# A change to a kernel

A Trainium2 kernel in Tile. Each change is traced through the code before it is run; then its result is given, and at the end why.

## The inputs

From the reference program:

~~~python
D_MODEL = 1024
BATCH = 1
SEQ = 256
DEPTH = 2
N_A_LAYERS = DEPTH // 2
N_B_LAYERS = DEPTH - N_A_LAYERS
N_META = 16
EPS = 1e-6
NEG_INF = -1e30
D_FF = 2816
GLA_HEADS = 4
GLA_DK = D_MODEL // 2 // GLA_HEADS
GLA_DV = D_MODEL // GLA_HEADS
GLA_QK = GLA_HEADS * GLA_DK
GLA_V = GLA_HEADS * GLA_DV
GLA_RANK = 16
GLA_TAU = 16.0
GLA_IN = 2 * GLA_QK + 2 * GLA_V + GLA_RANK
CHUNK = 64
N_Q_HEADS = 16
N_KV_HEADS = 4
HEAD_DIM = 64
GROUP = N_Q_HEADS // N_KV_HEADS
WINDOW = 128
ROT_DIM = HEAD_DIM // 4
ROPE_THETA = 500000.0
DEPTH_2 = 1
HG_HEADS = 4
HG_DK = 128
HG_DV = 128
HG_KEY_WIDTH = HG_HEADS * HG_DK
HG_WIDTH = HG_HEADS * HG_DV
HG_CHUNK = 64
MB_HEADS = 8
MB_DH = 64
MB_WIDTH = MB_HEADS * MB_DH
MB_BLOCK = 256
MB_TOPK = 3
MB_QCHUNK = 16
REL_BUCKETS = 32
REL_MAX_DIST = 128
N_GROUPS = 4
EXPERTS_PER_GROUP = 8
N_EXPERTS = N_GROUPS * EXPERTS_PER_GROUP
TOP_K = 2
EXPERT_HIDDEN = 512
MOE_BLOCK = 128
DN_ALPHA = (2.0 * DEPTH_2) ** 0.25
DN_BETA = (8.0 * DEPTH_2) ** -0.25
def setup_inputs(seed=0):
    out = dict(first_inputs(seed))
    for name, value in second_inputs(seed + 1).items():
        if name != "x":
            out[name + "_2"] = value
    return out
def setup_inputs(seed=0):
    import zlib
    import numpy as np
    out = dict(_drawn_inputs(seed))
    spreads = {}
    factors = {'gla_norm': 2.706,
     'kv_norm': 3.182,
     'swa_sinks': 8.0,
     'b_in_2': 8.0,
     'lb_logits_2': 7.995,
     'hg_norm_g_2': 3.565,
     'rel_bias_2': 3.22,
     'b_group_2': 38.335,
     'b_expert_2': 24.197,
     'ln2_b_2': 2.809}
    for name, (base, spread) in spreads.items():
        noise = np.random.default_rng([zlib.crc32(name.encode()), seed]).standard_normal(out[name].shape)
        drawn = base * np.exp(spread * noise) if base else spread * noise
        out[name] = __import__('jax').numpy.asarray(drawn.astype(out[name].dtype))
    for name, factor in factors.items():
        out[name] = (out[name] * factor).astype(out[name].dtype)
    return out
~~~

## The kernel

This version passes the check below. Parts that the changes do not touch are left out, as marked.

~~~python
import itertools
import math
from contextlib import ExitStack, contextmanager
import numpy as np
import concourse.bass as bass
import concourse.tile as tile
from concourse import mybir
F32 = mybir.dt.float32
F32R = mybir.dt.float32r
AF = mybir.ActivationFunctionType
ALU = mybir.AluOpType
AX = mybir.AxisListType.X
PSUM = bass.MemoryType.PSUM
P = 128
D = 1024
KT = D // P
NM = 16
S = 256
L = NM + S
DFF = 2816
NF = DFF // P
EPS = 1e-6
CH = 2048
HALF = 1024
NEG = -1e30
NE = 32
CAP = 64
ALPHA = 2.0 ** 0.25
CUTS = ((0, NM), (NM, P), (NM + P, P))
NATIVE = ((("gu", 1),), (("gu", 1),))
# ... lines 31 to 52 stand in the diff
    (3, 3): (3,), (3, 4): (4,), (3, 5): (5,), (3, 6): (6,), (3, 7): (7,),
}
class Weights:
    def __init__(self, raw, n):
        self.raw, self.n, self.parts = raw, n, {}
    def __call__(self, c, n):
        hi, lo = self.parts[c // HALF]
        c %= HALF
        return hi[:, c : c + n], lo[:, c : c + n]
class ExpertWeights:
    def __init__(self, net):
        self.net = net
        self.pieces = []
        for e in range(NE + 1):
            if e < NE:
# ... lines 68 to 88 stand in the diff
                kind, e, k = self.pieces[2 * n]
# ... lines 90 to 96 stand in the diff
            return k in FIRST
        return (kind, k) in NATIVE[e % 2]
    def splits(self, most=99, later=None):
        net = self.net
        while most and self.nsplit < len(self.pieces):
            i = self.nsplit
            if self.live >= (len(net.pairs) if i < len(self.pieces) - END else ROOM):
                return
            self.nsplit += 1
            if self.native(i):
                continue
            ring = net.pairs[net.half % len(net.pairs)]
            net.half += 1
            hi = ring.tile([P, HALF], F32R, tag="whi", name="whi")
            lo = ring.tile([P, HALF], F32R, tag="wlo", name="wlo")
            w = self.chunks[i // 2]
            src = w.raw[:, i % 2 * D : i % 2 * D + D]
            w.parts[i % 2] = (hi, lo)
            self.live += 1
            most -= 1
            if later is None:
                net.split(hi, lo, src)
                self.used(i)
            else:
                net.nc.scalar.copy(hi, src)
                later.append((i, lo, src, hi.bitcast(F32)))
    def low(self, i, lo, src, hi):
        self.net.TT(lo, src, hi, op=ALU.subtract)
        self.used(i)
    def used(self, i):
        self.left[i // 2] -= 1
        self.loads()
    def product(self, i, pss, xs, first, last, js=(0, 1)):
        mmul = self.net.mmul
        chunk = self.chunks[i // 2]
        if self.native(i):
            for j in js:
                c = i % 2 * D + j * 512
                wj = chunk.raw[:, c : c + 512]
                mmul(pss[j], xs.bitcast(F32), wj, start=first, stop=last)
            if 1 in js:
                self.used(i)
            return
        hi, lo = chunk.parts[i % 2]
        for part in (0, 1):
            for j in js:
                sl = slice(j * 512, j * 512 + 512)
                w = (hi, lo)[part][:, sl]
                mmul(pss[j], xs, w, start=first and not part, stop=last and part == 1)
        self.live -= 1 in js
class Feed:
    def __init__(self, net, ps, acc, T, gain, nxt, nT, ahead, split):
        self.net, self.T, self.nT, self.nxt, self.gain = net, T, nT, nxt, gain
# ... lines 150 to 153 left out
        net.mmul(pn, net.ones, acc, start=True, stop=False)
        net.mmul(pn, net.ones, last, start=False, stop=True)
# ... lines 156 to 168 left out
    def update(self, k):
        net, T = self.net, self.T
        if k:
            t = net.t(T)
            net.TT(t, net.y[:, k, :T], self.r, op=ALU.mult)
            self.add(k, t)
    def add(self, k, t):
        net, T = self.net, self.T
# ... lines 177 to 179 left out
        src = net.h[:, k, L - self.nT :]
# ... lines 181 to 183 left out
        net.act(hi, src, AF.Copy, scale=net.gains[:, self.nxt, k : k + 1])
        self.sq.append(net.square(src, self.nT))
    def low(self, k):
        net = self.net
        hi, lo = net.xh[:, k, : self.nT].bitcast(F32), net.xl[:, k, : self.nT]
        src = net.h[:, k, L - self.nT :]
# ... lines 190 to 193 left out
        net.stt(lo, src, g, hi, op0=ALU.mult, op1=ALU.subtract)
    def lead(self, get, ntile, x, T):
        net, ws = self.net, self.ahead
        pss = [net.mm()[:, :T] for _ in range(4)]
        pn = None if self.nxt is None else net.ax("ps_sum")[:, :T]
        def product(k, part):
            for i, j in ((0, 0), (1, 0)) if part == 0 else ((0, 1),):
                for m in range(4):
                    w = ws[m // 2]((k * 2 + m % 2) * P, P)[i]
# ... lines 203 to 209 left out
        for k in range(KT):
            self.update(k)
# ... lines 212 to 231 left out
        net.order.close()
        return pss
class Lead:
    def __init__(self, net, W, x, T):
        self.net, self.W, self.x, self.T, self.q = net, W, x, T, 0
    def step(self, q):
        net, T = self.net, self.T
        if not q:
            self.pss = [net.mm()[:, :T] for _ in range(4)]
            self.ws = [net.weights(self.W[c]) for c in range(2)]
        xq = (self.x[0][:, q, :T], self.x[1][:, q, :T])
        for m in range(4):
            w = self.ws[m // 2]((q * 2 + m % 2) * P, P)
            net.mm3(self.pss[m], w, xq, q == 0, q == KT - 1)
        self.q = q + 1
class Net:
    def __init__(self, nc, tc, A, ctx):
# ... lines 249 to 254 left out
        self.ordered = ctx.enter_context(ExitStack())
        pool = lambda name, bufs: ctx.enter_context(tc.tile_pool(name=name, bufs=bufs))
        self.const = pool("const", 1)
        self.raw = pool("raw", RAW)
        self.whl = pool("whl", WHL)
        self.yp = pool("yp", 1)
        self.xs = pool("xs", 1)
        self.xh = self.xs.tile([P, KT, L], F32R, tag="xh", name="xh")
        self.xl = self.xs.tile([P, KT, L], F32R, tag="xl", name="xl")
        self.pairs, self.half = [self.whl], 0
    @contextmanager
    def dense_pools(self):
        with ExitStack() as st:
            pool = lambda **k: st.enter_context(self.tc.tile_pool(**k))
            self.xp = pool(name="xp", bufs=1)
            self.h = self.xp.tile([P, KT, L], F32, name="h")
            self.tmp = pool(name="tmp", bufs=2)
            self.pmm = pool(name="pmm", bufs=5, space=PSUM)
            self.pax = pool(name="pax", bufs=3, space=PSUM)
            yield
    def consts(self, pool, names, temp=None):
        for k in names:
            ap = self.A[k]
            shape = list(ap.shape)
            if k.startswith("mask_b"):
                n = shape[1] * shape[2]
                raw = (temp or self.raw).tile([P, n if temp else CH], F32, tag="raw", name="raw_mask")[:, :n]
                self.nc.gpsimd.dma_start(raw, ap)
                t = pool.tile(shape, mybir.dt.uint8, name="c_" + k)
                self.V.tensor_copy(t, raw.rearrange("p (l t) -> p l t", t=P))
            else:
                t = pool.tile(shape, F32, name="c_" + k)
                self.nc.gpsimd.dma_start(t, ap)
            self.c[k] = t
    def mm(self, name="mm"):
        return self.pmm.tile([P, 512], F32, tag="mm", name=name)
    def ax(self, name="ax"):
        return self.pax.tile([P, 512], F32, tag="ax", name=name)
    def t(self, n, bufs=7):
        return self.tmp.tile([P, L], F32, tag="t", name="t", bufs=bufs)[:, :n]
    def work(self, n, tag):
        bufs = 1 if tag == "rstd" else 2
        return self.tmp.tile([P, L], F32, tag=tag, name=tag, bufs=bufs)[:, :n]
    def keep_warm(self, n, after=None, bank=None):
        x = self.ones if after is None else after[:, :P]
        ps = (bank or self.ax)("warm")[:, :P]
        for _ in range(n):
            self.mmul(ps, self.ones, x, start=True, stop=True)
    def ln_exp(self, after):
        with self.tc.issue_after(after.ins):
            self.nc.scalar.preload_act_table_set("natural_log_exp_and_others")
# ... lines 306 to 313 stand in the diff
    def split_hi(self, w, i):
        src = w.raw[:, i * HALF : i * HALF + HALF]
        hi = self.whl.tile([P, HALF], F32R, tag="whi", name="whi")
        lo = self.whl.tile([P, HALF], F32R, tag="wlo", name="wlo")
        self.nc.scalar.copy(hi, src)
        w.parts[i] = (hi, lo)
        return lambda: self.TT(lo, src, hi.bitcast(F32), op=ALU.subtract)
    def split_weights(self, w):
        with ExitStack() as st:
            if self.guard:
                self.guard[0] -= 1
                for ins in self.guard[1:]:
                    st.enter_context(self.tc.issue_after(ins.ins))
                if not self.guard[0]:
                    self.guard = None
            for i in range(2):
                if i not in w.parts:
                    self.split_hi(w, i)()
        return w
    def weights(self, ap):
        return self.split_weights(self.load(ap))
    def mm3(self, ps, w, x, start, stop):
        self.mmul(ps, w[0], x[0], start=start, stop=False)
        self.mmul(ps, w[0], x[1], start=False, stop=False)
        self.mmul(ps, w[1], x[0], start=False, stop=stop)
    def rstd(self, parts, T, n, eps_tile, tag="rstd"):
        ps = self.ax("ps_sum")[:, :T]
        for i, p in enumerate(parts):
            self.mmul(ps, self.ones, p, start=i == 0, stop=i == len(parts) - 1)
        return self.rstd_of(ps, T, n, eps_tile, tag)
    def rstd_of(self, ps, T, n, eps_tile, tag, then=None, use=None, guard=0):
        s, r0, w, a = (self.t(T) for _ in range(4))
        self.act(s, ps, AF.Ln, bias=eps_tile, scale=1.0 / n)
        first = self.act(r0, s, AF.Exp, scale=-0.5)
        self.V.tensor_scalar(
            w, ps, -0.5 / n, self.mhalf_eps[id(eps_tile)], op0=ALU.mult, op1=ALU.add
        )
        if then:
            then()
        self.TT(a, r0, r0, op=ALU.mult)
        if use:
            use(r0, None)
        self.TT(a, a, w, op=ALU.mult)
        if use:
            use(r0, a)
        r = self.work(T, tag)
        last = self.stt(r, a, 1.5, r0, op0=ALU.add, op1=ALU.mult)
        if guard:
            self.guard = [guard, first, last]
# ... lines 363 to 367 left out
    def add_sq(self, acc, src, T, first):
        if first:
            self.act(acc, src, AF.Square)
        else:
            sq = self.square(src, T)
            self.TT(acc, acc, sq, op=ALU.add)
# ... lines 374 to 376 left out
    def tiles(self, get, nk, ntile, x, T, evac, lead=False, first=None, then=None, early=False):
        ps = {}
        if self.feed:
            feed, self.feed = self.feed, None
            given = dict(enumerate(feed.ahead))
            ps = dict(enumerate(feed.lead(get, ntile, x, T)))
            if first:
                first()
# ... lines 385 to 392 left out
        def step(w, i, m, k):
# ... lines 394 to 397 left out
            if k == nk - 1:
                if first and m == 0:
                    first()
                evac(m, ps[m])
        c = fed
        if lead:
            ws = [get(0), get(1)]
            for k in range(nk):
                for m in range(4):
                    step(ws[m // 2], m % 2, m, k)
# ... lines 408 to 410 left out
        for c in range(c, ntile // 2):
            w = w or given.get(c) or get(c)
            now, w = w, None
            if c + 1 < ntile // 2 and early:
                w = get(c + 1)
# ... lines 416 to 423 left out
    def linear_tok(self, W, x, evac):
        pss = [self.mm("pt0"), self.mm("pt1")]
        for c in range(2):
            w = self.weights(W[c])
# ... lines 428 to 439 left out
        src = self.h[:, k, L - T :]
# ... lines 441 to 445 left out
        self.act(hi, src, AF.Copy, scale=g)
        self.stt(lo, src, g, hi.bitcast(F32), op0=ALU.mult, op1=ALU.subtract)
    def sum_sq(self, T):
        acc = self.work(T, "acc")
        for k in range(KT):
            self.add_sq(acc, self.h[:, k, L - T :], T, k == 0)
        return acc
# ... lines 453 to 460 left out
    def out_proj(self, W, nk, x, T, j, half, nxt, nT, ahead, lead=None, chunks=None):
        acc = self.work(T, "acc")
        def evac(m, ps):
            self.add_sq(acc, ps, T, m == 0)
# ... lines 465 to 467 left out
        chunks = chunks or {}
        def weight(m, q):
            c, i = divmod(m * nk + q, 16) if nk > KT else (m // 2, q * 2 + m % 2)
            if c not in chunks:
                chunks[c] = self.weights(W[c])
            return chunks[c](i * P, P)
        def step(ps, m, q):
            xq = (x[0][:, q, :T], x[1][:, q, :T])
            self.mm3(ps, weight(m, q), xq, q == 0, q == nk - 1)
        first = 4 if lead else 0
        if lead:
            while lead.q < nk:
# ... lines 480 to 482 left out
        for m in range(first, KT - 1):
# ... lines 484 to 488 left out
        ahead = [self.load(w) for w in ahead]
# ... lines 490 to 493 left out
        self.order = ExitStack()
        self.order.enter_context(order)
        ps = self.mm()[:, :T]
        cuts = (0, 6, 14, 22) if nk > KT else (0, 2, 4, 8)
        split = lambda: [self.split_hi(ahead[c], i) for c, i in itertools.islice(todo, 1)]
# ... lines 499 to 504 left out
        self.feed = Feed(self, ps, acc, T, gain, nxt, nT, ahead, split)
    def ffn(self, T, layer, which, nxt, nT, ahead, r=None, between=None):
# ... lines 507 to 510 left out
        R = [r]
        def first():
            R[0] = self.rstd_h(T) if r is None else r
        with self.tc.tile_pool(name="ffn", bufs=1) as fp:
# ... lines 515 to 531 left out
            def get(c):
                if idx == 0 and c < 2:
                    return self.split_weights(self.early[c])
                return self.weights(A["w_ffn_in"][idx, c])
            W, chunks = A["w_ffn_out"][idx], {}
            def then():
                chunks[0] = self.weights(W[0])
            args = dict(lead=True, first=first, then=then, early=EARLY)
            self.linear(get, KT, 2 * NF, x, T, evac, **args)
# ... lines 541 to 543 left out
            self.out_proj(W, NF, f, T, j0 + 1, True, nxt, nT, ahead, chunks=chunks)
# ... lines 545 to 554 left out
    def gla(self):
# ... lines 556 to 558 left out
        R = []
        with self.tc.tile_pool(name="gla", bufs=1) as gp:
            sr = gp.tile([P, 8, T], F32, name="sr")
            for hd in range(4):
# ... lines 563 to 572 left out
                get = lambda c: self.weights(A["gla_w_in"][2 * hd + c])
                first = (lambda: R.append(self.rstd_h(T))) if hd == 0 else None
                self.linear(get, KT, 4, x, T, evac, lead=hd == 0, first=first)
# ... lines 576 to 582 left out
            get = lambda c: self.weights(A["gla_w_in"][8 + c])
            self.linear(get, KT, 8, x, T, evac_r)
# ... lines 585 to 591 left out
    def gla_decay(self, gp, x, r):
        T = L
        wlr = self.raw.tile([P, CH], F32, tag="raw", name="wlr")[:, : KT * NM]
# ... lines 595 to 607 left out
        for n, (t0, tn) in enumerate(CUTS):
# ... lines 609 to 616 left out
            gk.append(g)
        return gk
    def gla_head(self, gp, hd, q, k, vM, vA, gk, ot):
# ... lines 620 to 636 left out
        for n, (src, c) in enumerate(((bA, 1), (bB, 2), (bB, 3))):
            ex(qd[:, L + n * P : L + n * P + P], src, c, 1.0)
        ex(kd[:, :NM], b[:, :NM], 0, -1.0)
        for n, (src, c) in enumerate(((bA, 1), (bA, 2), (bB, 3))):
# ... lines 641 to 644 left out
        mult = dict(op0=ALU.mult, op1=ALU.mult)
# ... lines 646 to 653 left out
        pm = self.ax("pm")[:NM, :T]
# ... lines 655 to 660 left out
        at, am = w(3 * P, "gat"), w(T, "gam")[:NM]
        self.nc.gpsimd.memset(at, 0.0)
# ... lines 663 to 665 left out
        V.copy_predicated(
            three(at), self.c["mask_b1"].broadcast_to([P, 2, P]), three(pa[:, : 3 * P])
        )
        V.copy_predicated(am[:, :NM], msk[:NM, :NM], pm[:, :NM])
        self.nc.scalar.copy(at[:, P : 2 * P], pa[:, P : 2 * P])
        self.nc.scalar.copy(am[:, NM:], pm[:, NM:])
        sqs, pos = [], []
        for j in range(2):
# ... lines 674 to 676 left out
            mmul(po[:, NM:], vA[:, 0, vs], at[:, : 2 * P], start=False, stop=False)
            mmul(po[:, NM + P :], vA[:, 1, vs], at[:, 2 * P :], start=False, stop=True)
            sqs.append(self.square(po, T))
            pos.append(po)
# ... lines 681 to 684 left out
    def turned(self, r, T, cos, sin):
        out = []
        for tag, table in (("cosr", cos), ("sinr", sin)):
            out.append(self.blk.tile([P, L], F32, tag=tag, name=tag)[:, :T])
            self.TT(out[-1], table, r, op=ALU.mult)
        return out
    def rope(self, dsts, src, T, tables):
        ps = self.ax("ps_rope")[:, :T]
        ab = [self.t(T) for _ in range(2)]
        for x, table in zip(ab, tables):
# ... lines 695 to 700 left out
    def shared_kv(self):
# ... lines 702 to 706 left out
        R = []
# ... lines 708 to 715 left out
        get = lambda c: self.weights(self.A["w_kv"][c])
        tables = []
        def first():
            R.append(self.rstd_h(T))
            tables.extend(self.turned(R[0], T, self.c["cos"], self.c["sin"]))
        self.linear(get, KT, 4, (self.xh, self.xl), T, evac, lead=True, first=first)
        return R[0]
    def swa(self):
        nc, A, T = self.nc, self.A, S
        x = (self.xh, self.xl)
        with self.tc.tile_pool(name="swa", bufs=1) as sp:
# ... lines 727 to 736 left out
            get = lambda c: self.weights(A["swa_w_q"][c])
            tables = []
            def first():
                r = self.rstd_h(T)
                tables.extend(self.turned(r, T, self.c["cos_q"], self.c["sin_q"]))
            tiles = self.tiles(get, KT, 8, x, T, evac, lead=True, first=first)
# ... lines 743 to 745 left out
            for p2 in range(2):
                for u, (n, jj) in enumerate(units):
                    pend.append((p2, n, jj, self.swa_scores(sp, q, p2, n, jj)))
# ... lines 749 to 757 left out
    def swa_scores(self, sp, q, p2, n, jj):
# ... lines 759 to 762 left out
        neg, den, es, mx = (st[:, i] for i in range(4))
        for j in range(2):
# ... lines 765 to 774 left out
            for z in range(2):
                hd = (2 * p2 + z) * 4 + jj * 2 + j
                c = 2 * z + j
                self.V.tensor_tensor_reduce(
# ... lines 779 to 785 left out
                    accum_out=mx[:, c : c + 1],
                )
        self.V.tensor_scalar(neg, mx, -1.0, None, op0=ALU.mult)
# ... lines 789 to 791 left out
        self.TT(two(es), sinks, two(mx), op=ALU.subtract)
# ... lines 793 to 836 left out
    def first_block(self):
        with self.tc.tile_pool(name="blk1", bufs=1) as self.blk:
# ... lines 839 to 867 left out
    def router(self):
        w, (g, b) = self.c["w_router"], (self.c["ln1_f"][:, i] for i in range(2))
        raw = self.raw.tile([P, CH], F32, tag="raw", name="bw")
        bw = raw[:, : KT * 36].rearrange("p (k e) -> p k e", k=KT)
        part = raw[:, KT * 36 : KT * 36 + 36]
# ... lines 873 to 878 left out
    def rel_bias_tiles(self, temp):
# ... lines 880 to 891 left out
        wr = self.attc.tile([P, CH], F32, name="wr")
        src = bass.AP(scr.tensor, scr.offset, [[1, P], [384, 8], [1, 256]])
# ... lines 894 to 918 left out
    def mixers(self, right):
# ... lines 920 to 926 left out
        mix, mix2 = (self.tc.tile_pool(name=name, bufs=1) for name in ("mix", "mix2"))
        with mix as mp, ExitStack() as early:
            logs = early.enter_context(mix2)
# ... lines 930 to 939 left out
            def silu(dst, src, b):
                s = self.t(T)
                marks.append(act(s, src, AF.Sigmoid, bias=b))
# ... lines 943 to 961 left out
            def lin(m0, m1, lead=False):
                get = lambda c: self.weights(A["w_in_2"][m0 // 2 + c])
                ev = lambda m, ps: evac(m0 + m, ps)
                self.linear(get, KT, m1 - m0, x, T, ev, lead)
# ... lines 966 to 985 left out
            ap = right.enter_context(self.tc.tile_pool(name="att", bufs=1, side="right"))
            at = ap.tile([P, 4, 3, P], F32, name="hat")
            nc.gpsimd.memset(at, 0.0)
            self.hgrn_scores(ap, at, 0, q, k, lfh, lfl)
            tok(vi, 0)
            self.hgrn_scores(ap, at, 1, q, k, lfh, lfl)
# ... lines 992 to 1001 left out
            self.hgrn_out(at, vi, sg, ho, oah, oal)
            right.close()
            raw2 = self.tc.tile_pool(name="raw2", bufs=RAW2, side="right")
            self.raw2 = self.ctx.enter_context(raw2)
            ch, cl = t_([KT, T], "ch", F32R, "qk"), t_([KT, T], "cl", F32R, "vv")
            for c in range(4):
                wg = self.weights(A["w_in_2"][14 + c])
                w = self.weights(A["w_proj"][c])
# ... lines 1010 to 1030 left out
            early.close()
            whl2 = self.tc.tile_pool(name="whl2", bufs=1, side="right", reuse_waits="tile")
            self.pairs = [self.whl] + [self.ctx.enter_context(whl2)] + [self.whl] * (WHL - 1)
# ... lines 1034 to 1045 left out
            for c in range(2):
                w = self.weights(A["w_out_2"][c])
# ... lines 1048 to 1054 left out
            ws = [self.weights(A["w_out_2"][c]) for c in (2, 3)]
            for n, j in ((0, 0), (0, 1), (1, 0), (1, 1)):
                for kk in range(4, KT):
                    product(ws[kk // 2 - 2], n, kk, (j,))
            self.expert_weights = ExpertWeights(self)
            self.expert_weights.splits(2)
            ET = mybir.EngineType
            engines = {ET.PE, ET.Activation, ET.DVE}
            self.ordered.enter_context(self.tc.manual_schedule(engines=engines))
            rt = self.tc.tile_pool(name="rt", bufs=1, side="right")
            self.rt_stack = self.ctx.enter_context(ExitStack())
            self.rt = self.rt_stack.enter_context(rt)
            return self.layer_norm_logits(z, ln1, t_([D], "xn", tag="vv"))
    def hgrn_scores(self, mp, at, hp, q, k, lfh, lfl):
# ... lines 1069 to 1072 left out
        for lv in range(9):
# ... lines 1074 to 1095 left out
            if lv == 0:
# ... lines 1097 to 1102 left out
                self.nc.scalar.copy(at[:, hs, 1], pv)
# ... lines 1104 to 1119 left out
            for i in range(2):
                V.copy_predicated(at[:, 2 * hp + i, 0:3:2], mask, pv[:, i])
    def hgrn_out(self, at, vi, sg, o, oh, ol):
        T = S
        for hd in range(4):
            hs = slice(hd * P, hd * P + P)
            po = self.ax("pho")[:, :T]
            a = at[:, hd]
# ... lines 1128 to 1195 left out
    def layer_norm_logits(self, z, ln1, xn1):
        V, TT, stt, act, nc, C = self.V, self.TT, self.stt, self.act, self.nc, self.c
        xt = self.yp.tile([P, 2, D], F32, tag="y", name="xt")
        xth = self.xs.tile([P, 2, D], F32R, tag="xh", name="xth")
# ... lines 1200 to 1208 left out
        def hi(n, cs):
            nc.scalar.copy(xth[:, n, cs], xt[:, n, cs])
        def lo(n, cs):
            TT(xtl[:, n, cs], xt[:, n, cs], xth[:, n, cs].bitcast(F32), op=ALU.subtract)
# ... lines 1213 to 1262 left out
        xtl = self.xs.tile([P, 2, D], F32R, tag="xl", name="xtl")
# ... lines 1264 to 1275 left out
        self.expert_weights.splits(WHI, self.later)
# ... lines 1277 to 1279 left out
        for name, es in (("el", slice(4, 36)), ("gl", slice(0, 4))):
            k = es.stop - es.start
            lg.append(rt.tile([P, 2, k], F32, name=name))
            TT(lg[-1], pv[:, :, es], br[:, :, es].broadcast_to([P, 2, k]), op=ALU.add)
        rest = ((1, 0), (0, 1), (1, 1))
        return xth, xtl, lg, [lambda n=n, j=j: lo(n, halves[j]) for n, j in rest]
    def route(self, lg, rest):
# ... lines 1287 to 1290 left out
        t_ = lambda shape, name: rt.tile([P] + shape, F32, name=name)
# ... lines 1292 to 1301 left out
        *_, (m1, o1), (gm, goh) = itertools.chain(
            *zip(first_max(el, 8, 8, "r1"), first_max(gl, 2, 4, "rg"))
# ... lines 1304 to 1310 left out
        small = lambda name, shape, dt=F32: self.const.tile([P] + shape, dt, name=name)
        rank, wgt = small("rank", [2, 32]), small("wgt", [2, 32])
        both = t_([2, 32], "both")
        grouped = lambda ap: ap.rearrange("p n (g e) -> p (n g) e", g=4)
        TT(grouped(both), o1, o2, op=ALU.add)
        TT(grouped(both), grouped(both), goh.broadcast_to([P, 8, 8]), op=ALU.mult)
        counts = [self.pgu.tile([P, 512], F32, tag="gu", name="rank") for _ in range(2)]
        counts = [ps[:, :32] for ps in (*counts, self.pm("counts"))]
        for i, ps in enumerate(counts):
            for n in range(min(i, 1) + 1):
                w = C["before"] if n == i else self.ones
                self.mmul(ps, w, both[:, n], start=n == 0, stop=n == min(i, 1))
        self.keep_warm(WARM5, bank=self.pm)
        rest.pop(0)()
        for n in range(2):
            stt(rank[:, n], counts[n], 1.0, both[:, n], op0=ALU.add, op1=ALU.mult)
        ex = t_([8, 1], "ex")
        act(ge, ge, AF.Exp)
        ci, cm = small("ci", [1], mybir.dt.int32), t_([1], "cm")
        rest.insert(1, lambda: V.reduce_max(cm, counts[2], axis=AX))
        def weights():
            pg = t_([2, 1], "pg")
            V.tensor_copy(ci, cm)
            TT(ex, m2, m1, op=ALU.subtract)
            act(ex, ex, AF.Exp)
            V.reduce_sum(pg, ge, axis=AX)
            e4, w1, w2 = ex.rearrange("p (n g) o -> p n (g o)", n=2), t_([2, 4], "w1"), t_([2, 4], "w2")
            stt(w1, e4, 1.0, pg.broadcast_to([P, 2, 4]), op0=ALU.add, op1=ALU.mult)
            V.reciprocal(w1, w1)
            TT(w1, w1, goh.rearrange("p (n g) o -> p n (g o)", n=2), op=ALU.mult)
            TT(w2, e4, w1, op=ALU.mult)
            for oh, w in ((o1, w1), (o2, w2)):
                wb = w.rearrange("p n (g o) -> p (n g) o", o=1).broadcast_to([P, 8, 8])
                TT(oh, oh, wb, op=ALU.mult)
            TT(grouped(wgt), o1, o2, op=ALU.add)
            return wgt
        return rank, ci, weights
    def pm(self, name):
        return self.pm_pool.tile([P, 512], F32, tag="pm", name=name)
    def moe(self, xth, xtl, lg, rest, out):
        nc, tc = self.nc, self.tc
        with ExitStack() as st:
            pool = lambda **k: st.enter_context(tc.tile_pool(reuse_waits="tile", **k))
            pacc = pool(name="pacc", bufs=1, space=PSUM)
            self.pgu = pool(name="pgu", bufs=2, space=PSUM)
            self.pm_pool = pool(name="pm", bufs=2, space=PSUM)
            acc = [
                [pacc.tile([P, 512], F32, name=f"acc{n}{j}") for j in range(2)]
                for n in range(2)
# ... lines 1360 to 1372 stand in the diff
                self.overflow(xth, xtl, rank, wgt, acc)
            self.layer_norm_out(acc, out)
    def residual(self, xth, xtl, acc, n, j):
        cs = slice(j * 512, j * 512 + 512)
# ... lines 1377 to 1388 stand in the diff
        def one_hot(q, parts):
            es = slice(4 * q, 4 * q + 4)
            if 0 in parts:
                G[q] = tile_([P, 2, 4, 2, CAP], "G", 2, F32R)
            io = C["iota"].rearrange("p (o c) -> p o c", o=1).broadcast_to([P, 4, CAP])
            for z, n in (divmod(i, 2) for i in parts):
                col = rank[:, n, es].rearrange("p (e o) -> p e o", o=1)
                col = col.broadcast_to([P, 4, CAP])
                TT(G[q][:, n, :, z], io, col, op=ALU.is_equal)
        def gather(q, k):
            ps = self.pm("pg")
            for z, src in enumerate((xth, xtl)):
                for n in range(2):
                    pz = ps[:, z * 256 : z * 256 + 256]
                    xk = src[:, n, k * P : k * P + P]
                    mmul(pz, xk, G[q][:, n, :, 0], start=n == 0, stop=n == 1)
            return ps
        def gathered(q, k, ps, copy):
            xq[q, k] = tile_([P, 4, 2, CAP], "xq", XQ, F32R)
            copy(xq[q, k], ps.rearrange("p (z e c) -> p e z c", z=2, e=4))
        def gate_up(i, e, k, pss):
            xs = xq[e // 4, k][:, e % 4].rearrange("p z c -> p (z c)")
            product(i, pss, xs, k == 0, k == KT - 1)
        def copy_sums(pss):
            gs = tile_([P, 2, 512], "gs")
            for j in range(2):
                nc.scalar.copy(gs[:, j], pss[j])
            return gs
        def turn(ps, gs, j):
            for k in range(4):
                po = ps[:, (4 * j + k) * CAP : (4 * j + k + 1) * CAP]
                mmul(po, gs[:, j, k * P : k * P + P], self.fold, start=True, stop=True)
        def hidden(ps):
            sl = tile_([P, 4 * CAP], "sl")
            act(sl, ps[:, : 4 * CAP], AF.Silu)
            TT(sl, sl, ps[:, 4 * CAP :], op=ALU.mult)
            return sl
        def hidden_split(hid):
            hT = tile_([P, 4, 2, CAP], "hT", 1, F32R)
            hv = hid.rearrange("p (k c) -> p k c", k=4)
            self.split(hT[:, :, 0], hT[:, :, 1], hv)
            return hT
        def slots(ps, e):
            ge = [
                G[e // 4][:, n, e % 4].rearrange("p z c -> p (z c)").bitcast(F32)
                for n in range(2)
            ]
            for n in range(2):
                nc.tensor.transpose(ps[:, n * P : n * P + P], ge[n], C["ident"])
            pw = ps[:, 2 * P : 2 * P + 1]
            for n in range(2):
                mmul(pw, ge[n], wgt[:, n, e : e + 1], start=n == 0, stop=n == 1)
            return ps
        def slots_copy(ps):
            sT = tile_([P, 2 * P], "sT", 2, F32R)
            nc.scalar.copy(sT, ps[:, : 2 * P])
            ws = tile_([P, 1], "ws", 2)
            V.tensor_copy(ws, ps[:, 2 * P : 2 * P + 1])
            return sT, ws
        def down(i, k, py, hT, js=(0, 1)):
            product(i, py, hT[:, k].rearrange("p z c -> p (z c)"), k == 0, k == 3, js)
        def weigh(y, py, ws, j):
            act(y[:, 0, j], py[j], AF.Copy, scale=ws)
            yh = y[:, 0, j].bitcast(F32)
            stt(y[:, 1, j], py[j], ws, yh, op0=ALU.mult, op1=ALU.subtract)
        def weighted(py, ws):
            y = self.yp.tile([P, 2, 2, 512], F32R, tag="y", name="ye")
            for j in range(2):
                weigh(y, py, ws, j)
            return y
        def scatter(e, sT, y, n, j):
            st = sT[:, n * P : n * P + P]
            last = e == NE - 1
            mmul(acc[n][j], st, y[:, 0, j], start=False, stop=False)
            mmul(acc[n][j], st, y[:, 1, j], start=False, stop=last)
# ... lines 1464 to 1469 stand in the diff
        def ahead(k):
            if k >= 2:
                copy = V.tensor_copy if k % 2 else nc.scalar.copy
                gathered(0, k - 2, first.pop(k - 2), copy)
            if k < KT:
                first[k] = gather(0, k)
        for k in range(4):
            ahead(k)
        splits()
        pend = {}
        gs = prev = new = None
        i = 0
        for e in range(-1, NE - 1):
            nxt = e + 1
            q, x = divmod(nxt, 4)
            pss = [self.pgu.tile([P, 512], F32, tag="gu", name="gu") for _ in range(2)]
            for k in range(KT):
                gate_up(i, nxt, k, pss)
                i += 1
                if e < 0 and k + 4 < KT + 2:
                    ahead(k + 4)
                for gq, gk, ps in pend.pop("gather", ()):
                    gathered(gq, gk, ps, nc.scalar.copy)
                if (x, k) in ONE_HOT and q + 1 < NE // 4:
                    one_hot(q + 1, ONE_HOT[x, k])
                if e == 0 and k == 0:
                    wgt = weights()
                    self.rt_stack.close()
                if e == 0 and k == 1:
                    one_hot(0, (2, 3))
                if e == 0 and 0 < k < 4:
                    self.residual(xth, xtl, acc, *divmod(k, 2))
                if e >= 0:
                    if k == TURN:
                        ph = self.pm("pht")
                        turn(ph, gs, 0)
                    if k == TURN + 1:
                        turn(ph, gs, 1)
                    if k == SLOTS:
                        pT = slots(self.pm("psT"), e)
                    if k == TURN + 2:
                        hid = hidden(ph)
                    if k == HSPLIT:
                        hT = hidden_split(hid)
                    if k == SLOTS + 1:
                        new = slots_copy(pT)
                if e > 0 and k in SCATTER:
                    scatter(e - 1, *prev, *SCATTER[k])
                if q + 1 < NE // 4:
                    for gk in GATHER.get((x, k), ()):
                        pend.setdefault("gather", []).append((q + 1, gk, gather(q + 1, gk)))
                if k < KT - 1:
# ... lines 1522 to 1527 stand in the diff
                py = [self.pm("py") for _ in range(2)]
                for k in range(4):
                    down(i, k, py, hT)
                    i += 1
                    if e > 0 and KT + k in SCATTER:
                        scatter(e - 1, *prev, *SCATTER[KT + k])
                    if k < (3 if e < NE - 2 else 1):
                        splits()
                if e < NE - 2:
                    prev = (new[0], weighted(py, new[1]))
                    splits()
        e = NE - 1
        ph, pT = (self.pgu.tile([P, 512], F32, tag="gu", name="last") for _ in range(2))
        for j in range(2):
            turn(ph, gs, j)
        slots(pT, e)
        later = []
        splits(len(ew.pieces) - ew.nsplit - 2)
        splits(1, later)
        ew.low(*later.pop())
        y = weighted(py, new[1])
        hid = hidden(ph)
        splits(1, later)
        hT = hidden_split(hid)
        last = slots_copy(pT)
        for piece in later:
            ew.low(*piece)
        for j in range(2):
            for n in range(2):
                scatter(e - 1, new[0], y, n, j)
        py = [self.pm("py") for _ in range(2)]
        y = self.yp.tile([P, 2, 2, 512], F32R, tag="y", name="ye")
        for j in range(2):
            for k in range(4):
                down(i + k, k, py, hT, (j,))
            weigh(y, py, last[1], j)
        for j in range(2):
            for n in range(2):
# ... lines 1566 to 1572 stand in the diff
        with self.tc.tile_pool(name="ln", bufs=1) as ln, order:
            new = lambda n, name: ln.tile([P, n], F32, name=name)
            sums, squares, shift, r1 = new(2, "sums"), new(2, "squares"), new(1, "shift"), new(1, "r1")
            junk = new(512, "junk")
            for j in range(2):
                act(junk, acc[1][j], AF.Identity, accum_out=sums[:, j : j + 1])
            self.nc.scalar.preload_act_table_set("sqrt_and_others")
            v = [new(D, f"v{n}") for n in range(2)]
            cols = [slice(j * 512, j * 512 + 512) for j in range(2)]
            g, b = ln2[:, 0], ln2[:, 1]
            bs, mv, r0 = new(12, "bs"), new(2, "mv"), new(1, "r0")
            bs = bs.rearrange("p (j s) -> p j s", j=2)
            for j in range(2):
                V.bn_stats(bs[:, j], acc[0][j])
            V.bn_aggr(mv, bs)
            mean = mv[:, 0:1]
            act(r0, mv[:, 1:2], AF.Sqrt, bias=self.eps5)
            def centre(n, j, c, op):
                cs = cols[j]
                stt(v[n][:, cs], acc[n][j], c, g[:, cs], op0=op, op1=ALU.mult)
            def scale(n, j, r):
                cs = cols[j]
                stt(v[n][:, cs], v[n][:, cs], r, b[:, cs], op0=ALU.mult, op1=ALU.add)
                self.nc.sync.dma_start(out[n * P : n * P + P, cs], v[n][:, cs])
            a, z = sums[:, 0:1], sums[:, 1:2]
            V.tensor_scalar(shift, a, z, -1.0 / D, op0=ALU.add, op1=ALU.mult)
            for j in range(2):
                act(junk, acc[1][j], AF.Square, bias=shift, accum_out=squares[:, j : j + 1])
            for j in range(2):
                centre(0, j, mean, ALU.subtract)
            V.reciprocal(r0, r0)
            for j in range(2):
                scale(0, j, r0)
            a, z = squares[:, 0:1], squares[:, 1:2]
            V.tensor_scalar(r1, a, z, 1.0 / D, op0=ALU.add, op1=ALU.mult)
            act(r1, r1, AF.Sqrt, bias=self.eps5)
            for j in range(2):
                centre(1, j, shift, ALU.add)
            V.reciprocal(r1, r1)
            for j in range(2):
                scale(1, j, r1)
    def overflow(self, xth, xtl, rank, wgt, acc):
        nc, A, C = self.nc, self.A, self.c
        V, TT = nc.vector, nc.vector.tensor_tensor
        mmul = nc.tensor.matmul
        with ExitStack() as st:
            pool = lambda **k: st.enter_context(self.tc.tile_pool(**k))
            ov = pool(name="ov", bufs=1)
            dr = pool(name="ovd", bufs=1, space=bass.MemoryType.DRAM)
            over = ov.tile([P, 2, NE], F32, name="over")
            V.tensor_scalar(over, rank, CAP + 0.5, None, op0=ALU.is_ge)
            TT(over, over, wgt, op=ALU.mult)
# ... lines 1625 to 1632 left out
            for k in range(KT):
                ps = self.pm("ox")[:, :S]
                for n in range(2):
                    for z, src in enumerate((xth, xtl)):
# ... lines 1637 to 1642 left out
            with self.tc.For_i(0, NE, 1) as e:
# ... lines 1644 to 1649 left out
                for c in range(4):
                    w = self.raw.tile([P, CH], F32, tag="raw", name="ow")
# ... lines 1652 to 1667 left out
                for c in range(2):
                    w = self.raw.tile([P, CH], F32, tag="raw", name="ow")
# ... lines 1670 to 1681 left out
            for n in range(2):
                for j in range(2):
# ... lines 1684 to 1689 left out
                    TT(acc[n][j], acc[n][j], t, op=ALU.add)
    def setup(self):
        nc = self.nc
        new = lambda shape, name: self.const.tile(shape, F32, name=name)
# ... lines 1694 to 1696 left out
        self.early = [self.load(w_in[0, c], start=False) for c in range(2)]
        def start(k, n, half=None):
            nc.sync.dma_start(self.h[:, k : k + n], self.A["h0"][:, k : k + n])
            for c in range(0 if half is None else 2):
                sl = slice(half * HALF, half * HALF + HALF)
                nc.sync.dma_start(self.early[c].raw[:, sl], w_in[0, c, :, sl])
# ... lines 1703 to 1714 left out
        self.mhalf_eps = {id(self.eps6): -0.5 * EPS, id(self.eps5): -0.5e-5}
        self.y = self.yp.tile([P, KT, L], F32, tag="y", name="y")
# ... lines 1717 to 1725 left out
def kmajor(w, cols):
    K, M = w.shape
# ... lines 1728 to 1730 left out
def layouts(i):
# ... lines 1732 to 1741 left out
    o["w_ffn_out"] = np.ascontiguousarray(w).reshape(4, NF // 2, P, CH)
# ... lines 1743 to 1764 left out
    o["w_tok_2"] = np.stack(
        [
            np.ascontiguousarray(
                w[:, c : c + 512].reshape(2, 4, P, 512).transpose(0, 2, 1, 3)
            ).reshape(2, P, CH)
# ... lines 1770 to 1779 left out
    o["w_out_2"] = np.ascontiguousarray(w).reshape(4, P, CH)
# ... lines 1781 to 1788 left out
    for name, src, n in (("w_gu", "w_gate_up_2", 4), ("w_dn", "w_down_2", 2)):
        w = a[src][0].reshape(NE, n, 2, P, D).transpose(0, 1, 3, 2, 4)
        o[name] = np.ascontiguousarray(w).reshape(NE, n, P, CH)
    ln = np.concatenate([a["ln2_g_2"], a["ln2_b_2"]])
    o["ln2"] = np.ascontiguousarray(np.broadcast_to(ln.reshape(-1), (P, 2 * D)))
# ... lines 1794 to 1827 left out
    for e in range(7):
# ... lines 1829 to 1831 left out
        levels.append(m)
        masks.append((si // (2 * b) == ti // (2 * b)) & (si < r) & (ti >= r))
    masks.append(si == ti)
# ... lines 1835 to 1841 left out
def build(nc, A, out):
    with tile.TileContext(nc) as tc, ExitStack() as ctx:
        net = Net(nc, tc, A, ctx)
        with net.dense_pools():
            net.setup()
            net.first_block()
            dram = tc.tile_pool(name="dram", bufs=1, space=bass.MemoryType.DRAM)
            right = ExitStack()
            with tc.tile_pool(name="blk2", bufs=1) as net.blk, dram as net.dram:
                attc = tc.tile_pool(name="attc", bufs=1, side="right")
                net.attc = right.enter_context(attc)
# ... lines 1853 to 1856 left out
def kernel(**inputs):
# ... lines 1858 to 1861 left out
    for name, a in layouts(inputs).items():
        arrays["in_" + name] = a
        A[name] = nc.dram_tensor(
            "in_" + name, a.shape, mybir.dt.from_np(a.dtype), kind="ExternalInput"
# ... lines 1866 to 1870 left out
~~~

## The check

Each version is built for the chip and then run in the instruction-level simulator with its race detector on. The run must end, and the outputs must be finite and agree with the reference within bounds. A version can fail by a data race, a semaphore race, a deadlock, NaN or inf, wrong values, a read of memory that it has not written, or a refusal by the build. The simulator fills memory that was never written with NaN and refuses most reads of bytes that still belong to an earlier tile. Tile gives a tile its slot at its first write; tiles of one tag take their slots in the order in which the code first writes them, while other ready work may be reordered; a deadlock over slots is found when the kernel is built. The race detector takes semaphore waits and drains, with what follows from them, as order. Queue order serves between TensorE's matmuls and transposes, except in the row-tile case below; on another engine it does not order a compute instruction's write after an earlier compute instruction's read, whatever the distance. It also counts as data races, when nothing orders them, two engines on one PSUM bank and 32-partition quadrant, reads included; two matmuls from different row tiles of one tiling mode into one bank and quadrant; and two Pool instructions in which different Q7 cores both read or both write the same 16 partitions, the cores being counted from each operand's start partition. A wait on an engine's compute instruction covers its earlier compute instructions. Most reads of SBUF or PSUM bytes last written under another tensor's name are refused, padding included.

## Change 1, to the kernel above

~~~diff
--- before.py
+++ after.py
@@ -31,22 +31,23 @@
 TURN = 2
 SLOTS = 4
 HSPLIT = 5
-FIRST = (1, 4)
+FIRST = (5,)
 WHI = 1
 WARM = 10
 WARM2 = 3
 WARM3 = 2
 WARM4 = 15
 WARM5 = 3
+ONCE = 3
+IN_Y = 7
 END = 14
 ROOM = 5
 EARLY = False
 RAW = 4
 WHL = 5
 RAW2 = 6
-RAW3 = 1
 SCATTER = {2: (0, 0), 4: (0, 1), 8: (1, 0), 9: (1, 1)}
-XQ = 11
+XQ = 10
 ONE_HOT = {(0, 5): (0,), (0, 6): (1,), (1, 0): (2,), (1, 6): (3,)}
 GATHER = {
     (1, 2): (0,), (1, 5): (1,), (2, 5): (2,),
@@ -68,21 +69,24 @@
                 self.pieces += [("gu", e, k) for k in range(KT)]
             if e:
                 self.pieces += [("dn", e - 1, k) for k in range(4)]
-        rings = [net.raw2] * RAW2 + [net.raw] * RAW
-        self.bufs = {id(net.raw2): RAW2, id(net.raw): RAW, None: RAW3}
-        self.rings, self.lap = rings, rings[:1] + [None] * RAW3 + rings[1:]
-        self.raw3, self.held = None, {k: [] for k in self.bufs}
-        self.chunks, self.left = [], [2] * (len(self.pieces) // 2)
+        self.chunks, self.left = {}, [2] * (len(self.pieces) // 2)
+        self.pools = {"raw2": (net.raw2, RAW2), "raw": (net.raw, RAW)}
+        self.held = {k: [] for k in ("raw2", "raw", "raw3", "once", "y")}
+        first = ["raw2"] * RAW2 + ["raw"] * RAW
+        ids = [n for n in range(len(self.left) + 1) if n not in (ONCE, IN_Y)]
+        at = len(first) + 2
+        ids[at:at] = [ONCE, IN_Y]
+        lap = first[1:] + ["raw2", "raw3"]
+        self.plan = list(zip(ids, itertools.chain(first, lap[-2:], ["once", "y"], itertools.cycle(lap))))
         self.nsplit = self.live = 0
         self.loads()
     def loads(self):
-        while len(self.chunks) <= len(self.left):
-            n, first = len(self.chunks), len(self.rings)
-            ring = self.rings[n] if n < first else self.lap[(n - first) % len(self.lap)]
-            key = ring and id(ring)
-            held, bufs = self.held[key], self.bufs[key]
-            ring = ring or self.raw3
-            if not ring or len(held) >= bufs and self.left[held[-bufs]]:
+        while len(self.chunks) < len(self.plan):
+            n, ring = self.plan[len(self.chunks)]
+            if ring not in self.pools:
+                return
+            (pool, bufs), held = self.pools[ring], self.held[ring]
+            if len(held) >= bufs and self.left[held[-bufs]]:
                 return
             held.append(n)
             if n < len(self.left):
@@ -90,7 +94,7 @@
                 src = self.net.A["w_gu" if kind == "gu" else "w_dn"][e, k // 2]
             else:
                 src = self.net.A["ln2"]
-            self.chunks.append(self.net.load(src, ring=ring))
+            self.chunks[n] = self.net.load(src, ring=pool, tag="y" if ring == "y" else "raw")
     def native(self, i):
         kind, e, k = self.pieces[i]
         if (kind, e) == ("gu", 0):
@@ -306,8 +310,8 @@
     def split(self, hi, lo, src):
         self.nc.scalar.copy(hi, src)
         self.TT(lo, src, hi.bitcast(F32), op=ALU.subtract)
-    def load(self, ap, n=CH, start=True, ring=None):
-        raw = (ring or self.raw).tile([P, CH], F32, tag="raw", name="raw")
+    def load(self, ap, n=CH, start=True, ring=None, tag="raw"):
+        raw = (ring or self.raw).tile([P, CH], F32, tag=tag, name="raw")
         if start:
             self.nc.sync.dma_start(raw[:, :n], ap)
         return Weights(raw, n)
@@ -1360,13 +1364,17 @@
             ]
             with ExitStack() as inner:
                 pool = lambda **k: inner.enter_context(tc.tile_pool(reuse_waits="tile", **k))
-                ml = pool(name="ml", bufs=1)
-                self.expert_weights.raw3 = pool(name="raw3", bufs=RAW3)
+                self.mg, raw3, self.mx = (pool(name=k, bufs=1) for k in ("mg", "raw3", "mx"))
+                self.once = ExitStack()
+                once = tc.tile_pool(name="once", bufs=1, reuse_waits="tile")
+                once = self.once.enter_context(once)
+                self.later_pool = lambda: pool(name="mh", bufs=1)
+                self.expert_weights.pools.update(raw3=(raw3, 1), once=(once, 1))
                 self.expert_weights.loads()
                 self.residual(xth, xtl, acc, 0, 0)
                 self.keep_warm(WARM4, bank=self.pm)
                 rank, ci, weights = self.route(lg, rest)
-                wgt = self.experts(ml, xth, xtl, rank, weights, rest, acc)
+                wgt = self.experts(xth, xtl, rank, weights, rest, acc)
                 self.ordered.close()
             rv = nc.values_load(ci[0:1, 0:1])
             with tc.If(rv > CAP):
@@ -1377,12 +1385,13 @@
         parts = ((self.sch, xth), (self.sch, xtl), (self.scl, xth))
         for i, (s, x) in enumerate(parts):
             self.mmul(acc[n][j], s, x[:, n, cs], start=i == 0, stop=False)
-    def experts(self, ml, xth, xtl, rank, weights, rest, acc):
+    def experts(self, xth, xtl, rank, weights, rest, acc):
         nc, A, C = self.nc, self.A, self.c
         V, TT, stt, mmul, act = self.V, self.TT, self.stt, self.mmul, self.act
-        tile_ = lambda shape, tag, bufs=1, dt=F32: ml.tile(
-            shape, dt, tag=tag, name=tag, bufs=bufs
-        )
+        pools = dict(G=self.mg, sT=self.mg, ws=self.mg, xq=self.mx)
+        def tile_(shape, tag, bufs=1, dt=F32):
+            pool = pools.get(tag) or pools["rest"]
+            return pool.tile(shape, dt, tag=tag, name=tag, bufs=bufs)
         ew = self.expert_weights
         product, splits = ew.product, ew.splits
         G, xq = {}, {}
@@ -1464,6 +1473,8 @@
         one_hot(0, (0, 1))
         for part in rest:
             part()
+        ew.pools["y"] = (self.yp, 1)
+        ew.loads()
         for piece in self.later:
             ew.low(*piece)
         first = {}
@@ -1522,6 +1533,9 @@
                     splits()
             for gq, gk, ps in pend.pop("gather", ()):
                 gathered(gq, gk, ps, nc.scalar.copy)
+            if e < 0:
+                self.once.close()
+                pools["rest"] = self.later_pool()
             gs = copy_sums(pss)
             splits()
             if e >= 0:
@@ -1566,7 +1580,7 @@
                 scatter(e, last[0], y, n, j)
         return wgt
     def layer_norm_out(self, acc, out):
-        ln2 = self.expert_weights.chunks[-1].raw.rearrange("p (i d) -> p i d", i=2)
+        ln2 = self.expert_weights.chunks[len(self.expert_weights.left)].raw.rearrange("p (i d) -> p i d", i=2)
         V, act, stt = self.V, self.act, self.stt
         ET = mybir.EngineType
         order = self.tc.manual_schedule(engines={ET.Activation, ET.DVE})
~~~

### Trace

1. The diff, in order.
 - Constants: `FIRST` (1,4) to (5,), `ONCE = 3`, `IN_Y = 7`, `RAW3` removed, `XQ` 11 to 10. The `GATHER` lines are context, unchanged.
 - `ExpertWeights.__init__`: `chunks` becomes a dict, and a `plan` of (chunk, ring) replaces `rings`/`lap`.
 - `loads`: walks `plan` and stops at a ring whose pool is absent. `load` gains `tag`.
 - `moe`: pool `ml` becomes `mg`, `mx` and a late `mh`; `raw3` sits between the first two, and `once` has its own stack.
 - `experts`: `tile_` picks a pool by tag, `yp` joins the rings after `rest`, and `once` closes after the e = -1 trip.
 - `layer_norm_out`: takes ln2 from the dict by key.

2. The plan. There are 32·12 = 384 pieces, so 192 chunks plus ln2 as id 192. Positions 0 to 9 hold ids 0,1,2,4,5,6,8,9,10,11 in raw2 ×6 and raw ×4. Position 10 is id 12 in raw2, 11 is id 13 in raw3, 12 is id 3 in once, 13 is id 7 in y. From 14 on, id equals position, and `lap` has 11 entries: raw2 ×5, raw ×4, raw2, raw3. Does a slot come back before its chunk is dead? `if len(held) >= bufs and self.left[held[-bufs]]` makes id 12 wait for 0, 14 for 1, 15 for 2, 16 for 4, 18 for 6, 19 for 8, 23 for 12, 24 for 13. Each is an older chunk, so this order is sound.

3. Is chunk 3 present when it is split? `splits(2)` and `splits(WHI, self.later)` take pieces 0, 1 and 2. `loads()` in `moe` then adds ids 13 and 3. The `splits()` after the first gathers starts with `live` = 3 and `len(net.pairs)` = 6, so it takes 3 and 4, skips native 5, and takes 6. Chunk 3 is in the dict. Piece 5 is read raw by `product`, which accepts it through `native`, and chunk 2 is loaded. No missing key.

4. Chunk 7 in `yp`, tag "y". The slot last held `xt`, whose readers are the `lo` parts. Of those in `rest`, one runs through `rest.pop(0)()`, the others in `for part in rest`, both ahead of `ew.pools["y"] = ...`. The next tile of that tag is `ye` in `weighted` at e = 0, after pieces 14 and 15 were split for `gate_up` at k = 6 and 7. The DMA fills all 2048 columns under its own name. Releases are tracked by Tile, so nothing here is unordered.

5. `once` and `mh`. Chunk 3 serves k = 6, 7 of expert 0, whose splits precede `self.once.close()`. `mh` opens after that close, on top of `mx`, so stack order holds. Before `mh` exists only tags G and xq are requested, both mapped. `gs`, `sl` and `hT` come afterwards, so `pools["rest"]` is set by then. In bytes per partition, old: G 8192, sT 2048, xq 22528, gs 4096, sl 1024, hT 2048, raw3 8192, sum 48128 plus ws. New: 8192 + 2048 + 8192 + 20480 + max(8192, 7168) = 47104 plus ws. Smaller, so space is no new concern.

6. ln2: position 192 gives (192-14) mod 11 = 2, which is raw2. That pool lives in `self.ctx`, so it survives the close of `inner`, and `overflow` uses only `raw`. The key `len(left)` = 192 exists.

7. `XQ = 10`. `xq[q, k] = tile_([P, 4, 2, CAP], "xq", XQ, F32R)` makes eight tiles per group of four experts, and `xs = xq[e // 4, k][:, e % 4]` reads each one for all four experts. So `xq[0, 0]` is last read by `gate_up` at x = 3, k = 0. Is there a free slot for every early tile of the next group? The unchanged table has (1,2) for tile 0, (1,5) for tile 1, (2,5) for tile 2, then (3,3) to (3,7) for tiles 3 to 7.

8. By hand for q = 0. The first eight tiles occupy slots 1 to 8. At x = 1, `xq[1, 0]` and `xq[1, 1]` take slots 9 and 10. At x = 2, k = 5, `gather(1, 2)` is issued, and its `gathered(..., nc.scalar.copy)` comes at k = 6. That is the eleventh tile. All ten slots are live, since expert 3 still has to read every tile of group 0. With 11 slots this tile had one, and tile 3, copied at (3,4), took the slot of `xq[0, 0]`, already read at (3,0). With 10, tile 2 needs that slot one expert too early.

9. Can the wait resolve? `ordered` holds `manual_schedule` over PE, Activation and DVE, so these engines keep the written order. The ScalarE copy at (2,6) waits for the release of `xq[0, 0]`, that is, for the PE read at (3,0). That matmul writes a fresh `pss` pair from `self.pgu`, which has `bufs=2`, both held by expert 2's `pss`. Those are freed by `gs = copy_sums(pss)`, two `nc.scalar.copy` calls after the (2,6) copy on ScalarE. `manual_schedule` keeps the written order on ScalarE, so they cannot overtake it. Copy at (2,6), PE at (3,0), `copy_sums` of expert 2, copy at (2,6): a cycle.

10. Is there an escape by another engine or reordering? The copy is named on `nc.scalar`. Its source `ps` also holds one of the two `pm` banks, and the `py` pair of e = 1 needs both before the PE order even reaches (3,0). That closes a second cycle through the same copy, so no way round appears.

11. Weighing. The riskiest-looking new accesses, `yp` and `once`, close in steps 4 and 5. The slot shortage does not depend on data or timing. It arises in the first group, and Tile finds slot deadlocks while the kernel is built, before any value exists. The forecast is a deadlock over the `xq` slots.

Verdict before the run: it deadlocks (chance of passing: 4 in 100).

### Result

The version deadlocked.

~~~text
DeadlockException: Deadlock detected!
Tile xq_15425 (needed by I-15426, InstTensorCopy from kernel.py::1417) is waiting for a slot of tag 'xq' (without tag= or offset=, a tile's tag is its name) of pool 'mx' (bufs=10); all of that tag's slots are held by xq_15022, xq_15029, xq_15056, xq_15071, xq_15086, xq_15101, xq_15116, xq_15126, xq_15218, xq_15275.
Tile py_15443 (needed by I-15445, InstMatmult from kernel.py::149) is waiting for a slot of tag 'pm' of pool 'pm' (bufs=2); all of that tag's slots are held by pg_15410, py_15442.
Tile raw_15497 (needed by I-15498, InstDMACopy from kernel.py::316) is waiting for a slot of tag 'raw' (without tag= or offset=, a tile's tag is its name) of pool 'raw2' (bufs=6); all of that tag's slots are held by raw_15182, raw_15184, raw_15186, raw_15348, raw_15379, raw_15419.
Tile raw_15503 (needed by I-15504, InstDMACopy from kernel.py::316) is waiting for a slot of tag 'raw' (without tag= or offset=, a tile's tag is its name) of pool 'raw' (bufs=4); all of that tag's slots are held by raw_15231, raw_15269, raw_15344, raw_15346.
Tile raw_15682 (needed by I-15683, InstDMACopy from kernel.py::316) is waiting for a slot of tag 'raw' (without tag= or offset=, a tile's tag is its name) of pool 'raw3' (bufs=1); all of that tag's slots are held by raw_15350.
If the tiles on a line above must be live at the same time, raise bufs= for their tag or give some of them another tag.
  line 1882, in kernel: build(nc, A, out)
  line 1857, in build: with tile.TileContext(nc) as tc, ExitStack() as ctx:
~~~

## Trying a fix

Steps 8 and 9 found it: xq_15425 is the eleventh tile of tag 'xq', copied at (2,6); its ten holders fill `XQ = 10`, and the py_15443 line shows step 10's bank shortage. The early gather of tile 2 must follow (3,0); raising `XQ` would undo the saving.

~~~diff
--- before.py
+++ after.py
@@ -51,5 +51,5 @@
 ONE_HOT = {(0, 5): (0,), (0, 6): (1,), (1, 0): (2,), (1, 6): (3,)}
 GATHER = {
-    (1, 2): (0,), (1, 5): (1,), (2, 5): (2,),
+    (1, 2): (0,), (1, 5): (1,), (3, 2): (2,),
     (3, 3): (3,), (3, 4): (4,), (3, 5): (5,), (3, 6): (6,), (3, 7): (7,),
 }
~~~

Tile 2 is now copied at (3,3), after the read of tile 0 at (3,0); tiles 3 to 7 follow reads of tiles 1 to 5. At k = 2 the `pm` pair holds `pht` and `pg`, as at (1,2), and the copy frees `pg` before the gather at (3,3). No space is added. A fault in the new rings or pools could still lie behind the deadlock, though their order recounts soundly. Chance of passing: 87 in 100.

The patched version passed the check.

The run confirms that `(3, 2): (2,)` removes the deadlock and that no second fault follows it in the check; the patched version was not run on a chip. The patch cures the fault for the check. `XQ = 10` and the rest of the change stay; given up is tile 2's early gather and its overlap with expert 2. By the code, `(3, 1)` would also follow the freeing read, but it was not tried.

## Why change 1 failed

A tile waits for a release of one of its tag's slots, as the message shows, and by the stated check a deadlock over slots is found when the kernel is built. With `manual_schedule` holding the written order on PE, Activation and DVE, the read that frees the slot must not itself wait for the copy that needs it, or for anything behind that copy. Here it does: PE reaches (3,0) only after the `py` matmuls of e = 1, and they need the bank that the copy at (2,6) frees. Before the change, `XQ = 11` gave tile 2 a slot of its own.

On a chip. The build stops while the instructions are being ordered, so no program exists and nothing reaches a chip.

The trace in hindsight. Steps 7 and 8 decided it, by counting eight plus two live tiles against ten slots. Step 10's second cycle is the one that the message prints. Step 9's cycle through `self.pgu` follows from the code, but the message names no 'gu' tile. Step 4's claim that `xt` was the last holder of tag "y" leans partly on left-out lines. Step 4 is also incomplete in naming only the `lo` parts as readers of `xt`: the printed `hi` copies from `xt` on ScalarE. That does not change its conclusion, since Tile tracks those reads too. The patched version keeps the `once` and `y` placements and the pool layout of steps 2 to 6, so its pass settles those doubts for this check.

To carry over. When a tag's `bufs` is cut in a software-pipelined loop whose order is fixed, count the live tiles at each early write in the schedule table. Check that the read which frees the reused slot is written before that write, or else that nothing on the way to the read, its engine's order included, waits for the write or for what stands behind it.
